# A change to a kernel

A Trainium2 kernel in Tile for eight cores. Each change is traced through the code before it is run; then its result is given, and at the end why.

## The reference

~~~python
import math
import jax, jax.numpy as jnp
from jax import lax
import numpy as np
D_MODEL = 1024
BATCH = 1
SEQ = 512
DEPTH = 1
N_META = 16
ATTN_HEADS = 4
ATTN_HEAD_DIM = 64
ATTN_VALUE_DIM = 2 * ATTN_HEAD_DIM
ATTN_WIDTH = ATTN_HEADS * ATTN_VALUE_DIM
CONV_WIDTH = D_MODEL - ATTN_WIDTH
CONV_K = 3
MIX_WIDTH = ATTN_WIDTH + CONV_WIDTH
IN_PROJ_WIDTH = 3 * ATTN_WIDTH + 3 * CONV_WIDTH
N_EXPERTS = 16
EC_CAPACITY_FACTOR = 2
D_FF_EXPERT = 2 * D_MODEL
ROPE_THETA = 10000.0
Q_BLOCK = 128
NORM_EPS = 1e-6
kernel_name = "hymba_diffattn_shortconv_ec_moe"
def rms_norm(x, g):
    xf = x.astype(jnp.float32)
    y = xf * lax.rsqrt(jnp.mean(xf * xf, axis=-1, keepdims=True) + NORM_EPS)
    return (y * g.astype(jnp.float32)).astype(x.dtype)
def rope_tables(n):
    d = ATTN_HEAD_DIM
    inv_freq = ROPE_THETA ** (-jnp.arange(0, d, 2, dtype=jnp.float32) / d)
    ang = jnp.arange(n, dtype=jnp.float32)[:, None] * inv_freq[None, :]
    ang = jnp.concatenate([ang, ang], axis=-1)
    return jnp.cos(ang), jnp.sin(ang)
def apply_rope(x, cos, sin):
    half = x.shape[-1] // 2
    x1, x2 = x[..., :half], x[..., half:]
    rot = jnp.concatenate([-x2, x1], axis=-1)
    return (x * cos + rot * sin).astype(x.dtype)
def diff_attention_group(q, k, v, lq1, lk1, lq2, lk2, subln_g, lam_init, cos, sin):
    B, L, _ = q.shape
    Lp = cos.shape[0]
    H, d = ATTN_HEADS, ATTN_HEAD_DIM
    pad = Lp - L
    q = jnp.pad(q.reshape(B, L, H, 2, d), ((0, 0), (0, pad), (0, 0), (0, 0), (0, 0)))
    k = jnp.pad(k.reshape(B, L, H, 2, d), ((0, 0), (0, pad), (0, 0), (0, 0), (0, 0)))
    v = jnp.pad(v.reshape(B, L, H, 2 * d), ((0, 0), (0, pad), (0, 0), (0, 0)))
    q = apply_rope(q.transpose(0, 2, 3, 1, 4), cos, sin)
    k = apply_rope(k.transpose(0, 2, 3, 1, 4), cos, sin)
    v32 = v.transpose(0, 2, 1, 3).astype(jnp.float32)
    lam = (jnp.exp(jnp.sum(lq1.astype(jnp.float32) * lk1.astype(jnp.float32)))
           - jnp.exp(jnp.sum(lq2.astype(jnp.float32) * lk2.astype(jnp.float32)))
           + lam_init)
    key_valid = jnp.arange(Lp) < L
    scale = d ** -0.5
    n_blk = Lp // Q_BLOCK
    qb = jnp.moveaxis(q.reshape(B, H, 2, n_blk, Q_BLOCK, d), 3, 0)
    def one_block(qi):
        s = jnp.einsum('bhiqd,bhikd->bhiqk', qi, k,
                       preferred_element_type=jnp.float32) * scale
        s = jnp.where(key_valid, s, jnp.finfo(jnp.float32).min)
        p = jax.nn.softmax(s, axis=-1)
        a = p[:, :, 0] - lam * p[:, :, 1]
        return jnp.einsum('bhqk,bhkv->bhqv', a, v32)
    o = lax.map(one_block, qb)
    o = o.transpose(1, 0, 3, 2, 4).reshape(B, Lp, H, 2 * d)[:, :L]
    o = rms_norm(o, subln_g) * (1.0 - lam_init)
    return o.reshape(B, L, ATTN_WIDTH).astype(q.dtype)
def centred_depthwise_conv(u, w):
    L = u.shape[1]
    half = CONV_K // 2
    up = jnp.pad(u, ((0, 0), (half, half), (0, 0)))
    return sum(w[j] * up[:, j:j + L] for j in range(CONV_K))
def expert_choice_ffn(h, w_router, w_gate, w_up, w_down):
    B, L, D = h.shape
    cap = EC_CAPACITY_FACTOR * L // N_EXPERTS
    def one_group(hs):
        logits = jnp.einsum('ld,de->le', hs, w_router, preferred_element_type=jnp.float32)
        aff = jax.nn.softmax(logits, axis=-1)
        g, idx = lax.top_k(aff.T, cap)
        xg = hs[idx]
        a = jnp.einsum('ecd,edf->ecf', xg, w_gate)
        u = jnp.einsum('ecd,edf->ecf', xg, w_up)
        y = jnp.einsum('ecf,efd->ecd', jax.nn.silu(a) * u, w_down)
        y = y * g[..., None].astype(y.dtype)
        out = jnp.zeros((L, D), y.dtype).at[idx.reshape(-1)].add(y.reshape(-1, D))
        return out.astype(hs.dtype)
    return lax.map(one_group, h)
def setup_float32(seed: int = 0) -> dict:
    key = jax.random.key(0)
    ks = jax.random.split(key, 20)
    f32 = jnp.float32
    nrm = lambda k, shape, s: jax.random.normal(k, shape, f32) * s
    gain = lambda k, shape: 1.0 + 0.02 * jax.random.normal(k, shape, f32)
    return {
        "x": nrm(ks[0], (BATCH, SEQ, D_MODEL), 1.0),
        "meta_tokens": nrm(ks[1], (N_META, D_MODEL), 1.0),
        "mix_norm_g": gain(ks[2], (DEPTH, D_MODEL)),
        "w_in": nrm(ks[3], (DEPTH, D_MODEL, IN_PROJ_WIDTH), D_MODEL ** -0.5),
        "conv_w": nrm(ks[4], (DEPTH, CONV_K, CONV_WIDTH), CONV_K ** -0.5),
        "lambda_q1": nrm(ks[5], (DEPTH, ATTN_HEAD_DIM), 0.1),
        "lambda_k1": nrm(ks[6], (DEPTH, ATTN_HEAD_DIM), 0.1),
        "lambda_q2": nrm(ks[7], (DEPTH, ATTN_HEAD_DIM), 0.1),
        "lambda_k2": nrm(ks[8], (DEPTH, ATTN_HEAD_DIM), 0.1),
        "attn_subln_g": gain(ks[9], (DEPTH, ATTN_VALUE_DIM)),
        "w_out": nrm(ks[10], (DEPTH, MIX_WIDTH, D_MODEL), MIX_WIDTH ** -0.5),
        "ffn_norm_g": gain(ks[11], (DEPTH, D_MODEL)),
        "w_router": nrm(ks[12], (DEPTH, D_MODEL, N_EXPERTS), D_MODEL ** -0.5),
        "w_gate": nrm(ks[13], (DEPTH, N_EXPERTS, D_MODEL, D_FF_EXPERT), D_MODEL ** -0.5),
        "w_up": nrm(ks[14], (DEPTH, N_EXPERTS, D_MODEL, D_FF_EXPERT), D_MODEL ** -0.5),
        "w_down": nrm(ks[15], (DEPTH, N_EXPERTS, D_FF_EXPERT, D_MODEL), D_FF_EXPERT ** -0.5),
        "final_norm_g": gain(ks[16], (D_MODEL,)),
    }
def reference_float32(x, meta_tokens, mix_norm_g, w_in, conv_w, lambda_q1, lambda_k1, lambda_q2,
              lambda_k2, attn_subln_g, w_out, ffn_norm_g, w_router, w_gate, w_up, w_down,
              final_norm_g):
    B = x.shape[0]
    meta = jnp.broadcast_to(meta_tokens.astype(x.dtype)[None], (B, N_META, D_MODEL))
    h = jnp.concatenate([meta, x], axis=1)
    L = h.shape[1]
    Lp = -(-L // Q_BLOCK) * Q_BLOCK
    cos, sin = rope_tables(Lp)
    splits = [ATTN_WIDTH, 2 * ATTN_WIDTH, 3 * ATTN_WIDTH,
              3 * ATTN_WIDTH + CONV_WIDTH, 3 * ATTN_WIDTH + 2 * CONV_WIDTH]
    for l in range(DEPTH):
        lam_init = 0.8 - 0.6 * math.exp(-0.3 * l)
        hn = rms_norm(h, mix_norm_g[l])
        proj = jnp.einsum('bld,dp->blp', hn, w_in[l])
        q, k, v, cx, cb, cc = jnp.split(proj, splits, axis=-1)
        attn = diff_attention_group(q, k, v, lambda_q1[l], lambda_k1[l], lambda_q2[l],
                                    lambda_k2[l], attn_subln_g[l], lam_init, cos, sin)
        conv = cb * centred_depthwise_conv(cc * cx, conv_w[l])
        mixed = jnp.concatenate([attn, conv.astype(attn.dtype)], axis=-1)
        h = h + jnp.einsum('blm,md->bld', mixed, w_out[l])
        h = h + expert_choice_ffn(rms_norm(h, ffn_norm_g[l]), w_router[l], w_gate[l],
                                  w_up[l], w_down[l])
    y = rms_norm(h, final_norm_g)
    return y[:, N_META:, :]
_drawn_inputs = setup_float32
def setup_float32(seed=0):
    import zlib
    import numpy as np
    out = dict(_drawn_inputs(seed))
    spreads = {}
    factors = {'lambda_q1': 8.0,
     'lambda_k2': 2.9,
     'attn_subln_g': 5.13,
     'ffn_norm_g': 4.893,
     'final_norm_g': 2.848}
    for name, (base, spread) in spreads.items():
        noise = np.random.default_rng([zlib.crc32(name.encode()), seed]).standard_normal(out[name].shape)
        drawn = base * np.exp(spread * noise) if base else spread * noise
        out[name] = __import__('jax').numpy.asarray(drawn.astype(out[name].dtype))
    for name, factor in factors.items():
        out[name] = (out[name] * factor).astype(out[name].dtype)
    return out
def setup_inputs():
    return {k: jnp.asarray(v).astype(jnp.bfloat16) for k, v in setup_float32(0).items()}
def reference(**inputs):
    out = reference_float32(**{k: v.astype(jnp.float32) for k, v in inputs.items()})
    return jax.tree.map(lambda v: v.astype(jnp.bfloat16), out)
~~~

## The kernel

This version passes the check below. Parts that the changes do not touch are left out, as marked.

~~~python
import contextlib
import ml_dtypes
import numpy as np
import concourse.bass as bass
from concourse import mybir
from concourse.libnrt import PhysicalAddress, get_dma_mask_from_physical, logical_to_physical_core_id
BF = mybir.dt.bfloat16
F16 = mybir.dt.float16
F32 = mybir.dt.float32
ALU = mybir.AluOpType
ACT = mybir.ActivationFunctionType
AX = mybir.AxisListType
GROUPS = [list(range(8))]
L = 528
CAP = 66
OWN = 64
OT = 80
D = 1024
KT = 8
TILES = [(16, 128), (144, 128), (272, 128), (400, 128), (0, 16)]
HALVES = [(0, 272), (272, 256)]
TINY = 1.5e-38
RING = 14
def input_shard_spec():
    ax = ("core_a", "core_b", "hbm")
    return {
        "w_gate": (None, ax, None, None),
        "w_up": (None, ax, None, None),
        "w_down": (None, ax, None, None),
    }
def _tables():
    j = np.arange(32, dtype=np.float32)
    inv = np.float32(10000.0) ** (-(2.0 * j) / np.float32(64.0))
    ang = np.arange(L, dtype=np.float32)[None, :] * inv.astype(np.float32)[:, None]
    cos = np.cos(ang).astype(np.float32)
    sin = np.sin(ang).astype(np.float32)
    esel = np.zeros((8, 32, 2, 128), dtype=np.float32)
    for c in range(8):
        for q in range(2):
            for z in range(2):
                esel[c, 16 * z + 2 * c + q, q, :] = 1.0
    return np.stack([cos, sin], axis=1), esel
def kernel(tc, ins, outs):
    nc = tc.nc
    V, S, G, T, SP = nc.vector, nc.scalar, nc.gpsimd, nc.tensor, nc.sync
    out = outs[0]
    x = ins["x"][0]
    meta = ins["meta_tokens"]
    w_in = ins["w_in"][0]
    cossin, esel = _tables()
    bf = ml_dtypes.bfloat16
    cs_d = nc.inline_tensor(cossin, name="cossin_tab")
    esel_d = nc.inline_tensor(esel.astype(np.float16), name="esel_tab")
    def sync_dep(a, b):
        tc.add_manual_dep(
            a.ins, b.ins.name,
            mybir.DependencyInfo(mybir.DependencyClass.Sync, mybir.DependencyReason.DATA),
            reason="pace",
        )
    with contextlib.ExitStack() as es:
        cp = es.enter_context(tc.sbuf_pool(name="const", bufs=1))
        ring = es.enter_context(tc.sbuf_pool(name="ring", bufs=RING))
        sp = es.enter_context(tc.sbuf_pool(name="work", bufs=1))
        rp = es.enter_context(tc.sbuf_pool(name="rot", bufs=3))
        rq = es.enter_context(tc.sbuf_pool(name="rq", bufs=4))
        acs = contextlib.ExitStack()
        ps2 = acs.enter_context(tc.psum_pool(name="ps2", bufs=2))
        ps1 = acs.enter_context(tc.psum_pool(name="ps1", bufs=2))
        psa = acs.enter_context(tc.psum_pool(name="psa", bufs=1))
        def big(name, dt=F32, shape=(128, 2, 512)):
            return ps2.tile(list(shape), dt, name=name, tag="big")
        def acc(name, dt=F32, shape=(128, 2, 512)):
            return psa.tile(list(shape), dt, name=name, tag="acc")
        def small(name, shape, dt=F32):
            return ps1.tile(list(shape), dt, name=name, tag="small")
        class Slab:
            def __init__(self, pool, nbytes, name, tag):
                self.ap = pool.tile([128, nbytes // 4], F32, name=name, tag=tag)[:]
                self.pos = 0
            def take(self, shape, dt=F32):
                size = 4 if dt == F32 else 2
                n = int(np.prod(shape[1:])) * size
                w = self.ap[0:shape[0], self.pos // 4:(self.pos + n + 3) // 4]
                self.pos += (n + 3) // 4 * 4
                assert self.pos <= self.ap.shape[1] * 4, (self.pos, self.ap.shape)
                w = w if dt == F32 else w.bitcast(dt)
                w = w[:, 0:n // size]
                if len(shape) == 2:
                    return w
                lab = "abcd"[:len(shape) - 1]
                kw = {ch: v for ch, v in zip(lab, shape[1:])}
                return w.rearrange("p (" + " ".join(lab) + ") -> p " + " ".join(lab), **kw)
        def rtile(name, shape, dt=F32):
            return Slab(rq, 2112, name, "rq").take(shape, dt)
        def fslab(name):
            return Slab(ring, 8192, name, "ring")
        F0, F1, F2, F3, F4, F5, F6 = [fslab(f"F{i}") for i in range(7)]
        T1 = Slab(sp, 16896, "T1a", "T1")
        T2 = Slab(sp, 16384, "T2a", "T2")
        T3 = Slab(sp, 18432, "T3a", "T3")
        T4 = Slab(sp, 10560, "T4a", "T4")
        ms = contextlib.ExitStack()
        ET = mybir.EngineType
        ms.enter_context(tc.manual_schedule(engines={ET.PE, ET.Activation, ET.DVE, ET.Pool, ET.SP}))
        xown = sp.tile([128, KT, OT], BF, name="xown")
        xt = T3.take([128, 5, D], BF)
        wqk = F0.take([128, KT, 2, 64], BF)
        wv = F1.take([128, KT, 128], BF)
        wx = F3.take([128, KT, 3, 64], BF)
        csT = F0.take([128, 2, L])
        cosT, sinT = csT[:, 0, :], csT[:, 1, :]
        ident = cp.tile([128, 128], BF, name="ident")
        gmix = cp.tile([8, 128], BF, name="gmix")
        grow = cp.tile([32, 128], BF, name="grow")
        lamv = cp.tile([1, 4, 64], BF, name="lamv")
        eselT = cp.tile([32, 2, 128], F16, name="eselT")
        gfr = cp.tile([1, D], BF, name="gfr")
        onesr = cp.tile([1, OWN], BF, name="onesr")
        epsT = cp.tile([128, 512], BF, name="epsT")
        iotaT = cp.tile([128, CAP], BF, name="iotaT")
        warm = cp.tile([1, 8], F32, name="warm")
        ss = sp.tile([128, 5], F32, name="ss")
        dm = cp.tile([128, 512], BF, name="dm")
        G.memset(ident[:], 0.0)
        G.affine_select(ident[:], ident[:], [[-1, 128]], ALU.not_equal, 1.0, base=0, channel_multiplier=1)
        V.memset(dm[:], 0.0)
        V.memset(warm[:], 0.0)
        V.memset(ss[:], 1.0)
        V.memset(grow[:], 0.0)
        S.dma_start(out=gmix[:], in_=ins["mix_norm_g"].rearrange("o (k p) -> (o k) p", p=128))
        S.dma_start(out=xt[0:16, 4, :], in_=meta[:, :])
        S.activation(warm[:], warm[:], ACT.Exp)
        for i in range(4):
            SP.dma_start(out=xt[:, i, :], in_=x[128 * i:128 * i + 128, :])
        SP.dma_start(out=csT[0:32], in_=cs_d[:, :, :])
        wo_a = T3.take([128, 4, D], BF)
        wo_c = T2.take([128, 8, D], BF)
        wo = ins["w_out"][0]
        pid = nc.sync.partition_id()
        gid = nc.gpsimd.partition_id()
        def wcol(dst, off, n, mul):
            SP.dma_start(out=dst, in_=w_in[:, bass.ds(mul + off, n)].rearrange("(k p) f -> p k f", p=128))
        wcol(wqk[:, :, 0, :], 0, 64, pid * 64)
        wcol(wqk[:, :, 1, :], 512, 64, pid * 64)
        wcol(wv, 1024, 128, (pid // 2) * 128)
        for b in (2, 0, 1):
            wcol(wx[:, :, b, :], 1536 + 512 * b, 64, pid * 64)
        prev = [SP.dma_start(out=wo_a, in_=wo[0:512, :].rearrange("(h p) d -> p h d", p=128))]
        SP.dma_start(out=grow[17:20, 0:64], in_=ins["conv_w"][0][:, bass.ds(pid * 64, 64)])
        SP.dma_start(out=grow[8:16, :], in_=ins["ffn_norm_g"].rearrange("o (k p) -> (o k) p", p=128))
        SP.dma_start(out=grow[16:17, :], in_=ins["attn_subln_g"][:, :])
        prev.append(SP.dma_start(out=wo_c[0:64], in_=wo[512:1024, :].rearrange("(r p) d -> p r d", p=64)))
        gu = {}
        wdt = {}
        def paced(dst, src):
            d = SP.dma_start(out=dst, in_=src)
            depth = 4 if len(prev) < 2 + 4 * RING else 8
            if len(prev) > depth:
                sync_dep(d, prev[-depth])
            prev.append(d)
        extra = {}
        def load(j):
            e, w = divmod(j, 12)
            if j in (14, 16):
                tag = "T1" if j == 14 else "T3"
                extra[0] = Slab(sp, 16896 if j == 14 else 18432, f"W{j}", tag)
            t = extra[0] if 14 <= j < 18 else Slab(ring, 8192, f"W{j}", "ring")
            if w < 8:
                for nm in ("w_gate", "w_up"):
                    p = gu[nm, e, w] = t.take([128, KT, 256], BF)
                    for hf in range(2):
                        yield
                        paced(p[:, 4 * hf:4 * hf + 4, :],
                              ins[nm][0, e][512 * hf:512 * hf + 512, 256 * w:256 * w + 256].rearrange("(k p) f -> p k f", p=128))
            else:
                q = w - 8
                p = wdt[e, q] = t.take([128, 16, 256], BF)
                for c in range(4):
                    yield
                    paced(p[:, 4 * c:4 * c + 4, :],
                          ins["w_down"][0, e][512 * c:512 * c + 512, 256 * q:256 * q + 256].rearrange("(k p) d -> p k d", p=128))
        def stream():
            for j in range(24):
                yield from load(j)
            while True:
                yield
        pieces = stream()
        next(pieces)
        loaded = [0]
        def load_to(n):
            while loaded[0] < min(int(4 * n), 96):
                next(pieces)
                loaded[0] += 1
        wr16 = rtile("wr16", [16, 64, 16], BF)
        smalls = [
            (wr16, ins["w_router"][0].rearrange("(a p) e -> a p e", p=64)),
            *((lamv[:, i, :], ins[n][:, :]) for i, n in enumerate(("lambda_q1", "lambda_q2", "lambda_k1", "lambda_k2"))),
            (eselT[:], esel_d[bass.ds(pid, 1), :, :, :].rearrange("o p a b -> (o p) a b")),
            (gfr[:], ins["final_norm_g"][None, :]),
        ]
        for i, (dst, src) in enumerate(smalls):
            load_to((i + 2) / 2)
            SP.dma_start(out=dst, in_=src)
        load_to(RING - 7)
        def zero_bank(ap, m, n):
            T.matmul(ap, zz[:, 0:m], zz[:, 0:n], start=True, stop=False)
        zz = cp.tile([128, 400], BF, name="zz")
        neghalf = cp.tile([128, 8], F32, name="neghalf")
        onesf = cp.tile([128, 128], F32, name="onesf")
        onesb = cp.tile([128, 1], BF, name="onesb")
        Kc = cp.tile([128, 4], F32, name="Kc")
        identf = cp.tile([128, 128], F32, name="identf")
        identh = cp.tile([128, 128], F16, name="identh")
        G.memset(neghalf[:], -0.5)
        G.memset(onesb[:], 1.0)
        for i in range(4):
            G.memset(Kc[:, i:i + 1], 511.0 - 128.0 * i)
        V.memset(zz[:], 0.0)
        V.memset(onesr[:], 1.0)
        epsb = cp.tile([128, 1], F32, name="epsb")
        V.memset(epsb[:], 1e-6 / 0.64)
        V.memset(onesf[:], 1.0)
        wqh = F1.take([128, KT, 128], F16)
        wql = F1.take([128, KT, 128], F16)
        qhi = F1.take([128, L], F16)
        wvh = F2.take([128, KT, 128], F16)
        wvl = F2.take([128, KT, 128], F16)
        qlo = F2.take([128, L], BF)
        ksh = F2.take([128, L], F16)
        klsh = F2.take([128, L], BF)
        R2 = F3.take([64, L])
        vh = F3.take([128, 5, 129], F16)
        vl = F3.take([128, 5, 128], F16)
        up = F4.take([64, L + 2])
        ccs = F4.take([64, L])
        cv = F4.take([64, L])
        chl = F4.take([128, 8, OT], F16)
        osb = F5.take([OT, 8, 128])
        Rb = F5.take([128, L])
        wch = F6.take([128, KT, 128], F16)
        wcl = F6.take([128, KT, 128], F16)
        wcc = F6.take([128, KT, 128], F16)
        G.memset(up, 0.0)
        G.memset(ksh, 0.0)
        G.memset(klsh, 0.0)
        G.memset(klsh[32:33, :], 256.0)
        G.memset(vh, 1.0)
        def dummy(t, n, w=512):
            for _ in range(n):
                T.matmul(t[:, 0, 0:w], dm[:, 0:128], dm[:, 0:w], start=True, stop=True)
        dacc = acc("dacc")
        dummy(dacc, 6)
        junk = rtile("junk", [128, D], BF)
        xT = T1.take([128, KT, L], BF)
        rstd = sp.tile([128, 5], F32, name="rstd")
        gm = cp.tile([128, KT], F32, name="gm")
        g1 = cp.tile([128, KT], F32, name="g1")
        g2 = cp.tile([128, KT], F32, name="g2")
        gsplit = [
            lambda: V.tensor_scalar(g2[:], gm[:], 2097153.0, None, op0=ALU.mult),
            lambda: V.tensor_tensor(g1[:], g2[:], gm[:], op=ALU.subtract),
            lambda: V.tensor_tensor(g1[:], g2[:], g1[:], op=ALU.subtract),
            lambda: V.tensor_tensor(g2[:], gm[:], g1[:], op=ALU.subtract),
        ]
        def row_rstd(c):
            G.tensor_scalar(rstd[:, c], ss[:, c], 1.0 / D, 1e-6, op0=ALU.mult, op1=ALU.add)
            G.tensor_tensor(rstd[:, c], rstd[:, c], neghalf[:, c], op=ALU.pow)
        def table_rows(t):
            for n in (32, 64):
                G.tensor_copy(t[n:2 * n], t[0:n])
        gps = big("gps", BF, (128, 8))
        for i in (0, 1, 2, 4, 3):
            t0, n = TILES[i]
            tp = small("tp", [128, KT, 128], BF)
            for k in range(KT):
                T.transpose(tp[:, k, 0:n], xt[:n, i, 128 * k:128 * k + 128], ident[:n, :n])
            if i == 0:
                T.transpose(gps[:, 0:8], gmix[:, :], ident[0:8, 0:8])
            V.tensor_copy(xT[:, :, t0:t0 + n], tp[:, :, 0:n])
            if i == 0:
                V.tensor_copy(gm[:], gps[:, 0:8])
            else:
                gsplit.pop(0)()
            S.activation(junk[:n, :], xt[:n, i, :], ACT.Square, accum_out=ss[:n, i:i + 1])
            dummy(dacc, (0, 1, 1, 4, 1)[i])
        row_rstd(slice(0, 3))
        table_rows(cosT)
        row_rstd(slice(3, 5))
        table_rows(sinT)
        def compare_tables():
            G.iota(iotaT[:], [[1, CAP]], base=0, channel_multiplier=0, allow_small_or_imprecise_dtypes=True)
            G.memset(epsT[:], TINY)
            G.affine_select(epsT[:, 0:128], epsT[:, 0:128], [[1, 128]], ALU.is_gt, 0.0, base=0, channel_multiplier=-1)
            for i in (1, 2, 3):
                e3 = epsT[:, 128 * i:128 * i + 128].rearrange("p (a b) -> p a b", b=16)
                G.affine_select(e3, e3, [[16, 8], [0, 16]], ALU.is_ge, 0.0, base=15, channel_multiplier=-1)
        def qk_split(k):
            src = wqk[:, k].rearrange("p t (h j) -> p t h j", h=2)
            V.tensor_scalar(wqh[:, k].rearrange("p (h t j) -> p t h j", h=2, t=2), src, g1[:, k:k + 1], None, op0=ALU.mult)
            S.activation(wql[:, k].rearrange("p (h t j) -> p t h j", h=2, t=2), src, ACT.Copy, scale=g2[:, k:k + 1])
# ... lines 301 to 303 left out
        def proj1(dst, hb, w, first, last):
            h0, hn_ = HALVES[hb]
            for k in range(KT):
                T.matmul(dst(hb), w[:, k, :], xT[:, k, h0:h0 + hn_], start=(first and k == 0), stop=(last and k == KT - 1))
# ... lines 308 to 349 left out
        mx = sp.tile([128, 5], BF, name="mx")
        def vproj(i):
            t0, n = TILES[i]
            m = 0
            for w in (wvh, wvl):
                for k in range(KT):
                    T.matmul(vps[:n, vsl[i], :], xT[:, k, t0:t0 + n], w[:, k, :], start=(m == 0), stop=(m == 15))
                    m += 1
        def maxpass(i):
            t0, n = TILES[i]
            sps = big("sps")
            for hv in range(2):
                T.matmul(sps[:n, hv, 0:264], qhi[:, t0:t0 + n], ksh[:, 264 * hv:264 * hv + 264], start=True, stop=True)
            V.reduce_max(mx[:n, i:i + 1], sps[:n, :, 0:264], axis=AX.XY)
# ... lines 364 to 392 left out
        for i, (t0, n) in enumerate(TILES):
            hb, c0 = (0, t0) if t0 < 272 else (1, t0 - 272)
            T.matmul(mrow[0:1, hb, c0:c0 + n], mx[:n, i:i + 1], ident[:n, :n], start=True, stop=True)
        for hb, (h0, hn_) in enumerate(HALVES):
            V.tensor_scalar(qhi[32:33, h0:h0 + hn_], mrow[0:1, hb, 0:hn_], -1.0 / 256, None, op0=ALU.mult)
        proj1(xbd, 1, wch, True, False)
        for hb, (h0, hn_) in enumerate(HALVES):
            hs = slice(h0, h0 + hn_)
            S.copy(cv[:, hs], ccps[hb][64:128, 0:hn_])
        G.tensor_copy(xown[:, :, 0:64], xT[:, :, bass.ds(gid * 64 + 16, 64)])
        G.tensor_copy(xown[:, :, 64:80], xT[:, :, 0:16])
        ph = T4.take([128, 5, L], F16)
        pl = T4.take([128, 5, L], F16)
        def oac(i):
            return oA[:, i, :] if i < 3 else oB[:] if i == 3 else o4
        def scores(i):
            t0, n = TILES[i]
            sps = big("sps")
            for hv in range(2):
                cs = slice(264 * hv, 264 * hv + 264)
                T.matmul(sps[:n, hv, 0:264], ksh[:, t0:t0 + n], qlo[:, cs], start=True, stop=False)
                T.matmul(sps[:n, hv, 0:264], ksh[:, t0:t0 + n], qhi[:, cs], start=False, stop=False)
                T.matmul(sps[:n, hv, 0:264], klsh[:, t0:t0 + n], qhi[:, cs], start=False, stop=True)
            pfs[i] = rtile("pf", [128, L])
            two = lambda t: t.rearrange("p (a b) -> p a b", a=2)
            S.activation(two(ph[:n, i, :]), sps[:n, :, 0:264], ACT.Exp, scale=0.125)
            S.activation(two(pfs[i])[:n], sps[:n, :, 0:264], ACT.Exp, scale=0.125)
        pfs = {}
        def pl_sub(i):
            n = TILES[i][1]
            V.tensor_tensor(pl[:n, i, :], pfs[i][:n, :], ph[:n, i, :], op=ALU.subtract)
        def pv_part(i, qi, last=False):
            t0, n = TILES[i]
            q0, qn = TILES[qi]
            o = oac(qi)
            qs = slice(q0, q0 + qn)
            if not last:
                T.matmul(o[:qn], ph[:n, i, qs], vh[:n, i, :], start=False, stop=False)
                T.matmul(o[:qn, 0:128], ph[:n, i, qs], vl[:n, i, :], start=False, stop=False)
            else:
                T.matmul(o[:qn], pl[:n, i, qs], vh[:n, i, :], start=False, stop=(i == 4 and qi in (2, 3, 4)))
        def pv(i):
            for grp in ((0, 1, 2), (3,)) if i == 4 else ((0, 1, 2, 3),):
                for last in (False, True):
                    for qi in grp:
                        pv_part(i, qi, last)
        def cc_evac(hb):
            h0, hn_ = HALVES[hb]
            hs = slice(h0, h0 + hn_)
            V.tensor_tensor(ccs[:, hs], ccps[hb][0:64, 0:hn_], cv[:, hs], op=ALU.add)
            G.tensor_tensor(ccs[:, hs], ccs[:, hs], R2[:, hs], op=ALU.mult)
        def u_evac(hb):
            h0, hn_ = HALVES[hb]
            hs = slice(h0, h0 + hn_)
            V.tensor_tensor(up[:, 1 + h0:1 + h0 + hn_], xbp[0:64, hb, 0:hn_], ccs[:, hs], op=ALU.mult)
        cc_evac(0)
        cc_evac(1)
        scores(0)
        proj1(xbd, 1, wcl, False, True)
        gps2 = small("gps2", [128, 32], BF)
        T.transpose(gps2[:, 0:32], grow[:, :], ident[0:32, 0:32])
        gcol = cp.tile([128, 32], F32, name="gcol")
        V.tensor_copy(gcol[:], gps2[:, 0:32])
        u_evac(0)
        u_evac(1)
        pl_sub(0)
        scores(1)
        oA = small("oA", [128, 3, 129])
        oB = small("oB", [128, 129])
        zero_bank(oA[:].rearrange("p a b -> p (a b)"), 128, 387)
        zero_bank(oB[:], 128, 129)
        pv(0)
        V.tensor_scalar(cv, up[:, 0:L], gcol[0:64, 17:18], None, op0=ALU.mult)
        V.scalar_tensor_tensor(cv, up[:, 1:L + 1], gcol[0:64, 18:19], cv, op0=ALU.mult, op1=ALU.add)
        pl_sub(1)
        scores(2)
        V.scalar_tensor_tensor(cv, up[:, 2:L + 2], gcol[0:64, 19:20], cv, op0=ALU.mult, op1=ALU.add)
        V.tensor_tensor(cv, cv, Rb[0:64, :], op=ALU.mult)
        pv(1)
        wrg = cp.tile([128, KT, 16], F32, name="wrg")
        lprod = cp.tile([1, 2, 64], F32, name="lprod")
        G.tensor_tensor(lprod[:], lamv[:, 0:2, :], lamv[:, 2:4, :], op=ALU.mult)
        for b in range(2):
            G.tensor_copy(wo_c[64:128, 4 * b:4 * b + 4], wo_c[0:64, 4 * b:4 * b + 4])
        lsum = cp.tile([1, 2], F32, name="lsum")
        V.reduce_sum(lsum[:], lprod[:], axis=AX.X)
        lexp = cp.tile([1, 2], F32, name="lexp")
        S.activation(lexp[:], lsum[:], ACT.Exp)
        nlam1 = cp.tile([1, 1], F32, name="nlam1")
        nlam = cp.tile([OT, 1], F32, name="nlam")
        pl_sub(2)
        scores(3)
        for hb, (h0, hn_) in enumerate(HALVES):
            hs = slice(h0, h0 + hn_)
            V.tensor_tensor(ccs[:, hs], xbp[64:128, hb, 0:hn_], cv[:, hs], op=ALU.mult)
        cvx = ccs[:, 16:L].rearrange("p (a b) -> p a b", a=8)
        cvm = ccs[:, 0:16].unsqueeze(1).to_broadcast([64, 8, 16])
        S.copy(chl[0:64, :, 0:64], cvx)
        S.copy(chl[0:64, :, 64:80], cvm)
        V.scalar_tensor_tensor(nlam1[:], lexp[:, 1:2], -0.2, lexp[:, 0:1], op0=ALU.add, op1=ALU.subtract)
        pv(2)
        pl_sub(3)
        scores(4)
        V.tensor_tensor(chl[64:128, :, 0:64], cvx, chl[0:64, :, 0:64], op=ALU.subtract)
        V.tensor_tensor(chl[64:128, :, 64:80], cvm, chl[0:64, :, 64:80], op=ALU.subtract)
        pl_sub(4)
        pv(3)
        o4 = acc("o4", F32, (16, 129))[:]
        zero_bank(o4, 16, 129)
        for i in range(5):
            for last in (False, True):
                pv_part(i, 4, last)
        pv(4)
        T1 = Slab(sp, 16896, "T1b", "T1")
        orx = T1.take([OT, 8, 128])
        crx = T1.take([128, 8, OT], F16)
        rc = sp.tile([128, 5], F32, name="rc")
        om = Slab(rq, 2112, "om", "rq").take([OT, 128])
        with tc.collective(replica_groups=GROUPS, shared_outs=[crx, orx], sems=3) as cc:
            i1 = cc.remote_dma_broadcast_einops(crx, chl, remote_sem=cc.sems[0], rearrange="R p S f -> S p R f")
            cc.wait_inc(cc.sems[0], i1, acquire=[crx])
            osv = osb[0:64].rearrange("p (i h) v -> p i h v", h=2)
            V.reciprocal(rc[0:16, 4:5], o4[0:16, 128:129])
            S.activation(om[64:80], o4[0:16, 0:128], ACT.Copy, scale=rc[0:16, 4:5])
            V.reciprocal(rc[:, 0:3], oA[:, :, 128])
            def o_evac(h):
                hs = slice(64 * h, 64 * h + 64)
                V.tensor_tensor(osv[:, 0:3, h, :], oA[hs, :, 0:128], rc[hs, 0:3].unsqueeze(2).to_broadcast([64, 3, 128]), op=ALU.mult)
            o_evac(0)
            V.reciprocal(rc[:, 3:4], oB[:, 128:129])
            o_evac(1)
            for h in range(2):
                hs = slice(64 * h, 64 * h + 64)
                S.activation(osv[:, 3, h, :], oB[hs, 0:128], ACT.Copy, scale=rc[hs, 3:4])
            i3 = cc.remote_dma_broadcast_einops(orx[64:80], om[64:80], remote_sem=cc.sems[2], repeat="R p f -> S p R f")
            i2 = cc.remote_dma_broadcast_einops(orx[0:64], osb[0:64], remote_sem=cc.sems[1], rearrange="R p S f -> S p R f")
            cc.wait_inc(cc.sems[2], i3, acquire=[orx[64:80]])
            cc.wait_inc(cc.sems[1], i2, acquire=[orx[0:64]])
        S.activation(warm[:], warm[:], ACT.Sqrt)
        load_to(RING)
        hps = [big(f"hps{b}", F32, (128, 4 * OT)) for b in range(2)]
        hpv = lambda dc: hps[dc // 4][:, OT * (dc % 4):OT * (dc % 4) + OT]
        for b in range(2):
            T.matmul(hps[b][:], ident[:], xown[:, 4 * b:4 * b + 4, :].rearrange("p a f -> p (a f)"), start=True, stop=False)
        for dc in range(KT):
            ds = slice(128 * dc, 128 * dc + 128)
            for r in range(8):
                T.matmul(hpv(dc), wo_c[:, r, ds], crx[:, r, :], start=False, stop=False)
        lw = acc("lw")
        lps = lw[0:OT, 0, 256:257]
        T.matmul(lps, onesf[0:1, 0:OT], nlam1[:], start=True, stop=True)
        V.tensor_copy(nlam[:], lps)
        dbig = lw[:, 1:2, :]
        dummy(dbig, 5)
        wrp = lw[:, 0, 0:128].rearrange("p (e k) -> p e k", e=16)
        def router_rows(es):
            for e in es:
                for h in range(2):
                    T.matmul(wrp[64 * h:64 * h + 64, e, :], wr16[:, :, e], ident[0:16, h:16:2], start=True, stop=True)
        router_rows(range(12))
        od = T1.take([OT, 4, 128])
        oh = T1.take([128, 4, OT], F16)
        ol = T1.take([128, 4, OT], F16)
        ov = orx.rearrange("p (h i) v -> p h i v", i=2)
        oss = sp.tile([OT, 4], F32, name="oss")
        junk2 = rtile("junk2", [128, D], BF)
        hnF = Slab(sp, 16384, "T2b", "T2").take([128, 4, D], F16)
        oneh = rtile("oneh", [128, 2, 4, CAP], F16)
        for a in (0, 2):
            V.scalar_tensor_tensor(od[:, a:a + 2], ov[:, a:a + 2, 1, :], nlam[:, 0:1], ov[:, a:a + 2, 0, :], op0=ALU.mult, op1=ALU.add)
            for h in (a, a + 1):
                if a == 0:
                    S.activation(junk2[:OT, 128 * h:128 * h + 128], od[:, h, :], ACT.Square, accum_out=oss[:, h:h + 1])
                else:
                    V.scalar_tensor_tensor(junk2[:OT, 128 * h:128 * h + 128], od[:, h, :], 1.0, od[:, h, :], op0=ALU.mult, op1=ALU.mult, accum_out=oss[:, h:h + 1])
        S.activation(oss[:], oss[:], ACT.Sqrt, scale=1.0 / 128 / 0.64, bias=epsb[:OT, 0:1])
        V.reciprocal(oss[:], oss[:])
        otps = {}
        for a in (0, 2):
            V.tensor_scalar(od[:, a], od[:, a], oss[:, a:a + 1], None, op0=ALU.mult)
            S.activation(od[:, a + 1], od[:, a + 1], ACT.Copy, scale=oss[:, a + 1:a + 2])
            otp = otps[a] = small("otp", [128, 2, OT])
            for h in range(2):
                T.transpose(otp[:, h, :], od[:, a + h, :], identf[:OT, :OT])
        dummy(dbig, 1)
        router_rows(range(12, 16))
        for a in (0, 2):
            otp = otps[a]
            S.activation(oh[:, a:a + 2], otp[:], ACT.Copy, scale=gcol[:, 16:17])
            V.scalar_tensor_tensor(ol[:, a:a + 2], otp[:], gcol[:, 16:17], oh[:, a:a + 2], op0=ALU.mult, op1=ALU.subtract)
            for dc in range(KT):
                ds = slice(128 * dc, 128 * dc + 128)
                for w in (oh, ol):
                    for h in (a, a + 1):
                        T.matmul(hpv(dc), wo_a[:, h, ds], w[:, h, :], start=False, stop=(w is ol and h == 3 and dc in (3, 7)))
        afl = sp.tile([32, L], F16, name="afl")
        afx = afl[:, 16:L].rearrange("q (g r p) -> q g r p", g=4, r=8)
        e2 = contextlib.ExitStack()
        cc = e2.enter_context(tc.collective(replica_groups=GROUPS, shared_outs=[afx, hnF], sems=2))
        V.tensor_tensor(wrg[:].rearrange("p k e -> p e k"), wrp, gcol[:, 8:16].unsqueeze(1).to_broadcast([128, 16, KT]), op=ALU.mult)
        h2T = sp.tile([128, KT, OT], F32, name="h2T")
        h2q = T1.take([128, KT, OT])
        lg = small("lg", [OT, 32])
        ssp = small("ssp", [OT, 32])
        S.activation(warm[:], warm[:], ACT.Exp)
        for b in range(2):
            v = hps[b][:].rearrange("p (a f) -> p a f", f=OT)
            V.tensor_copy(h2T[:, 4 * b:4 * b + 4, :], v)
            S.activation(h2q[:, 4 * b:4 * b + 4, :], v, ACT.Square)
        h2s = sp.tile([128, 2, OT], F32, name="h2s")
        lmx = sp.tile([OT, 1], F32, name="lmx")
        lgm = sp.tile([OT, 16], F32, name="lgm")
        for b in range(2):
            V.reduce_sum(h2s[:, b, :], h2q[:, 4 * b:4 * b + 4, :].rearrange("p a f -> p f a"), axis=AX.X)
        dummy(dbig, 1)
        for dc in range(KT):
            T.matmul(lg[:, 0:16], h2T[:, dc, :], wrg[:, dc, :], start=(dc == 0), stop=(dc == KT - 1))
        for b in range(2):
            T.matmul(ssp[:, 0:1], h2s[:, b, :], onesf[:, 0:1], start=(b == 0), stop=(b == 1))
        V.reduce_max(lmx[:], lg[:, 0:16], axis=AX.X)
        htp = big("htp")
        for dc in range(KT):
            T.transpose(htp[:OWN, dc // 4, 128 * (dc % 4):128 * (dc % 4) + 128], h2T[:, dc, 0:OWN], identf[:])
        dbig = acc("dbig2")
        dummy(dbig, 4)
        hr = sp.tile([OT, 1], F32, name="hr")
        V.tensor_scalar(hr[:], ssp[:, 0:1], 1.0 / D, 1e-6, op0=ALU.mult, op1=ALU.add)
        G.tensor_tensor(hr[:], hr[:], neghalf[:OT, 0:1], op=ALU.pow)
        V.tensor_scalar(lgm[:], lg[:, 0:16], lmx[:, 0:1], None, op0=ALU.subtract)
        aex = sp.tile([OT, 16], F32, name="aex")
        asum = sp.tile([OT, 1], F32, name="asum")
        S.activation(aex[:], lgm[:], ACT.Exp, scale=hr[:], accum_out=asum[:])
        arc = sp.tile([OT, 1], F32, name="arc")
        V.reciprocal(arc[:], asum[:])
        arcs = sp.tile([OT, 1], F32, name="arcs")
        a2 = sp.tile([OT, 2, 16], F16, name="a2")
        V.tensor_scalar(arcs[:], arc[:], 1024.0, None, op0=ALU.mult)
        V.tensor_scalar(a2[:, 0, :], aex[:], arc[:, 0:1], 1024.0, op0=ALU.mult, op1=ALU.mult)
        V.scalar_tensor_tensor(a2[:, 1, :], aex[:], arcs[:, 0:1], a2[:, 0, :], op0=ALU.mult, op1=ALU.subtract)
        afp = small("afp", [32, OT], F16)
        T.transpose(afp[:], a2[:].rearrange("p a b -> p (a b)"), identh[:OT, :OT])
        afT = sp.tile([32, OWN], F16, name="afT")
        V.tensor_copy(afT[:], afp[:, 0:OWN])
        V.tensor_copy(afl[:, 0:16], afp[:, OWN:OT])
        gf = sp.tile([OWN, D], BF, name="gf")
        gfp = big("gfp")
        for b in range(2):
            T.matmul(gfp[:OWN, b, :], onesr[:], gfr[:, 512 * b:512 * b + 512], start=True, stop=True)
            V.tensor_copy(gf[:, 512 * b:512 * b + 512], gfp[:OWN, b, :])
        load_to(18)
        hn = rtile("hn", [OWN, D], F16)
        for b in range(2):
            S.activation(hn[:, 512 * b:512 * b + 512], htp[:OWN, b, :], ACT.Copy, scale=hr[:OWN])
        h2N = sp.tile([OWN, D], F32, name="h2N")
        S.copy(h2N[:], htp[:OWN].rearrange("p a b -> p (a b)"))
        S.activation(warm[:], warm[:], ACT.Silu)
        xg = []
        def gather(e, gps_):
            for dc in range(KT):
                for g in range(4):
                    T.matmul(
                        gps_[dc // 4][:, CAP * (dc % 4):CAP * (dc % 4) + CAP], hnF[:, g, 128 * dc:128 * dc + 128],
                        oneh[:, e, g, :], start=(g == 0), stop=(g == 3),
                    )
        def gather_evac(e, gps_):
            xge = sp.tile([128, KT, CAP], BF, name=f"xg{e}")
            for b in range(2):
                V.tensor_tensor(
                    xge[:, 4 * b:4 * b + 4, :], gps_[b].rearrange("p (a f) -> p a f", a=4),
                    gcol[:, 8 + 4 * b:12 + 4 * b].unsqueeze(2).to_broadcast([128, 4, CAP]), op=ALU.mult,
                )
            xg.append(xge)
        hTs = []
        one = small
        def gate_up(e, fb):
            gp = one("gup", [128, 4, CAP])
            for q, nm in enumerate(("w_gate", "w_up")):
                for c in range(2):
                    for k in range(KT):
                        T.matmul(gp[:, 2 * q + c, :], gu[nm, e, fb][:, k, 128 * c:128 * c + 128], xg[e][:, k, :], start=(k == 0), stop=(k == KT - 1))
            sg = rp.tile([128, 2, CAP], F32, name="sg")
            S.activation(sg[:], gp[:, 0:2, :], ACT.Silu)
            V.tensor_tensor(hTs[e][:, 2 * fb:2 * fb + 2, :], gp[:, 2:4, :], sg[:], op=ALU.mult)
        DM = (4, 2, 2, 1, 0, 2, 2)
        with e2:
            i1 = cc.remote_dma_broadcast_einops(afx, afT[:], remote_sem=cc.sems[0], repeat="R q (g p) -> S q g R p", sizes={"g": 4})
            i2 = cc.remote_dma_broadcast_einops(hnF, hn, remote_sem=cc.sems[1], repeat="R (g p) f -> S (R p) g f", sizes={"g": 4})
            cc.wait_inc(cc.sems[0], i1, acquire=[afx])
            cc.wait_inc(cc.sems[1], i2, acquire=[hnF])
            rkt = acc("rkt")
            dacc2 = rkt[:, 1:2, :]
            dummy(dacc2, DM[0])
            cps = small("cps", [128, 40])
            cpa = cps[:, 0:8].rearrange("p (i j) -> p i j", j=2)
            for i in range(4):
                T.matmul(cpa[:, i, :], afl[:, 16 + 128 * i:144 + 128 * i], eselT[:, :, 0], start=True, stop=True)
            for j in range(2):
                T.matmul(cps[:, 8 + 16 * j:24 + 16 * j], eselT[:, j, :], afl[:, 0:16], start=True, stop=True)
            rpss = [big("rps0", F32, (128, 512)), small("rps1", [128, 512])]
            for j in range(2):
                T.matmul(rpss[j][:], eselT[:, j, :], afl[:, 16:L], start=True, stop=True)
            acm = sp.tile([128, 40], F32, name="acm")
            V.tensor_copy(acm[:], cps[:])
            acol = acm[:, 0:8].rearrange("p (i j) -> p i j", j=2)
            mcm = rtile("mcm", [128, 2, 4, 17])
            for j in range(2):
                G.tensor_copy(mcm[:, j, :, 16], Kc[:])
            kcm = sp.tile([128, 2, 4], F32, name="kcm")
            for j in range(2):
                for i in range(4):
                    G.tensor_scalar(mcm[:, j, i, 0:16], acm[:, 8 + 16 * j:24 + 16 * j], acol[:, i, j:j + 1], None, op0=ALU.is_ge)
            cmp_ = Slab(sp, 10560, "T4b", "T4").take([128, 2, 4, 512], BF)
            rs = sp.tile([128, 2, 4], F32, name="rs")
            rsh = sp.tile([128, 2, 4], F16, name="rsh")
            rkb = sp.tile([128, 2, 4], BF, name="rkb")
            def rank_cmp(j, i):
                w = 512 - 128 * i
                V.scalar_tensor_tensor(
                    cmp_[:, j, i, 0:w], rpss[j][:, 128 * i:512], acol[:, i, j:j + 1], epsT[:, 0:w],
                    op0=ALU.subtract, op1=ALU.is_lt, accum_out=rs[:, j, i:i + 1],
                )
            def rank_add(j, i):
                for g in range(i + 1, 4):
                    c0 = 128 * (g - i)
                    T.matmul(rkps[j][:, g:g + 1], cmp_[:, j, i, c0:c0 + 128], onesb[:], start=False, stop=False)
            def rank_sum(j):
                T.matmul(rkps[j], identh[:], rsh[:, j, :], start=False, stop=True)
                V.tensor_copy(rkb[:, j, :], rkps[j])
                V.tensor_tensor(
                    oneh[:, j], iotaT[:, 0:CAP].unsqueeze(1).to_broadcast([128, 4, CAP]),
                    rkb[:, j, :].unsqueeze(2).to_broadcast([128, 4, CAP]), op=ALU.is_equal,
                )
            rkps = [rkt[:, 0, 4 * j:4 * j + 4] for j in range(2)]
            zero_bank(rkps[0], 128, 4)
            xg0p = [big(f"xg0p{b}", F32, (128, 4 * CAP))[:] for b in range(2)]
            dummy(dacc2, DM[1])
            for i in range(4):
                rank_cmp(0, i)
                rank_add(0, i)
                if i < 3:
                    dummy(dacc2, DM[2 + i])
            V.reduce_sum(kcm[:, 0], mcm[:, 0], axis=AX.X)
            V.tensor_tensor(rsh[:, 0, :], kcm[:, 0], rs[:, 0, :], op=ALU.subtract)
            rank_sum(0)
            dummy(dacc2, DM[5])
            gather(0, xg0p)
            for i in range(3):
                rank_cmp(1, i)
            dummy(dacc2, DM[6])
            gather_evac(0, xg0p)
            rank_cmp(1, 3)
# ... lines 744 to 755 left out
        def bank(tag, shape, dt=F32, name=None):
            return psn.tile(list(shape), dt, name=name or tag, tag=tag)
        def one(name, shape, dt=F32):
            return psm.tile(list(shape), dt, name=name, tag="one")
# ... lines 760 to 767 left out
        E = cslab.take([128, 4, 128], BF)
# ... lines 769 to 771 left out
        cq = sp.tile([OWN, 4], F32, name="cq")
        c3 = sp.tile([OWN, 1], F32, name="c3")
        V.memset(cq[:, 3:4], 1e-6)
        cols = sp.tile([OWN, 1], F32, name="cols")
        fr = sp.tile([OWN, 1], F32, name="fr")
# ... lines 777 to 779 left out
        eye = sp.tile([128, 16], F32, name="eye")
# ... lines 781 to 787 left out
        def down(e, q, mid=None):
            yT = yTs[e, q] = rp.tile([128, 2, CAP], BF, name="yT")
            ytp = one("ytp", [128, 2, CAP])
            for dc in range(2):
                if dc == 1 and mid:
                    mid()
                for fc in range(16):
                    T.matmul(ytp[:, dc, :], wdt[e, q][:, fc, 128 * dc:128 * dc + 128], hTs[e][:, fc, :], start=(fc == 0), stop=(fc == 15))
            V.tensor_copy(yT[:], ytp[:])
        def rows(e, q):
            ytr = bank("ytr", (CAP, 256), BF)
            for dc in range(2):
                T.transpose(ytr[:, 128 * dc:128 * dc + 128], yTs[e, q][:, dc, :], ident[:])
            V.tensor_copy(yS[e][0:CAP, 256 * q:256 * q + 256], ytr[:])
        rv = {}
        ct = {}
        def scatter(q, e, gs=range(4)):
            n = 1 if q == 3 else 2
            for g in gs:
                if e == 0 and g % n == 0:
                    tag = (("ctA", "ctB"), ("ctC", "cm2"), ("cm01", "one"), ("ctC", "cm2", "cm01", "one"))[q][g // n]
                    t = one(f"ct{q}", [128, n, 256]) if tag == "one" else bank(tag, (128, n, 256), F32, f"ct{q}")
                    ct.setdefault(q, []).append(t)
                T.matmul(
                    ct[q][g // n][:, g % n, :], sT[:, e, g, :], yS[e][:, 256 * q:256 * q + 256],
                    start=(e == 0 and g % n == 0), stop=(e == 1 and g % n == n - 1),
                )
        def evac_a(q):
            V.tensor_scalar(csb[q][:, 0:2, :], ct[q][0][:], 1.0 / 1024, None, op0=ALU.mult)
        def send(q):
            cs = csb[q]
            def put(g0, g1, sem):
                i1 = cc.remote_dma_broadcast_einops(rv[q][:, g0:g1], cs[:, g0:g1], remote_sem=cc.sems[sem], rearrange="R (S p) g f -> S (R p) g f")
                cc.wait_inc(cc.sems[sem], i1, acquire=[rv[q][:, g0:g1]])
# ... lines 822 to 830 left out
        def reduce_bank(q, t):
            cmt[q] = t[:]
            cm[q] = t[0:OWN]
        def reduce(q):
            for g in range(4):
                T.matmul(cmt[q], E[:, g, :], rv[q][:, g, :], start=(g == 0 and q < 2), stop=(g == 3))
        def preload(q, t):
            reduce_bank(q, t)
            zero_bank(t[:], 128, 256)
            S.copy(cm[q], h2N[:, 256 * q:256 * q + 256])
        def free(n):
            load_to(RING + 6 + max(0, n - 2))
# ... lines 843 to 871 left out
            def finish(q):
                qs = slice(256 * q, 256 * q + 256)
                if q < 2:
                    V.tensor_tensor(hA[:, qs], cm[q], h2N[:, qs], op=ALU.add)
                if q == 1:
                    V.scalar_tensor_tensor(jk2, hA[:, qs], 1.0 / 1024, hA[:, qs], op0=ALU.mult, op1=ALU.mult, accum_out=cq[:, 1:2])
                else:
                    S.activation(jk[:, 256 * (q // 2):256 * (q // 2) + 256], cm[q] if q else hA[:, qs], ACT.Square, scale=1.0 / 32, accum_out=c3[:] if q == 3 else cq[:, q:q + 1])
                if q >= 2:
                    V.tensor_tensor(hG[:, qs], cm[q], gf[:, qs], op=ALU.mult)
                if q == 2:
                    V.reduce_sum(cols[:], cq[:], axis=AX.X)
# ... lines 884 to 897 left out
            def last(c):
                for fc in range(4 * c, 4 * c + 4):
                    for h in range(2):
                        T.matmul(y3[h][:], hTs[1][:, fc, :], wdt[1, 3][:, fc, 128 * h:128 * h + 128], start=(fc == 0), stop=(fc == 15))
# ... lines 902 to 952 left out
        with tc.If(pid == 0):
            SP.dma_start(out=o2[:, 0, :], in_=fo[:])
            SP.dma_start(out=o2[:, 1:8, q3], in_=fall[:, 1:8, q3])
            for rs in (slice(1, 3), *parts[1:]):
                SP.dma_start(out=o2[:, rs, rest], in_=fall[:, rs, rest])
~~~

## The check

Each version is built for the chip and then run in the instruction-level simulator with its race detector on. The run must end, and the outputs must be finite and agree with the reference within bounds. A version can fail by a data race, a semaphore race, a deadlock, NaN or inf, wrong values, a read of memory that it has not written, or a refusal by the build. The simulator fills memory that was never written with NaN and refuses most reads of bytes that still belong to an earlier tile. Tile gives a tile its slot at its first write; tiles of one tag take their slots in the order in which the code first writes them, while other ready work may be reordered; a deadlock over slots is found when the kernel is built.

## Change 1, to the kernel above

~~~diff
--- before.py
+++ after.py
@@ -132,7 +132,7 @@
         S.activation(warm[:], warm[:], ACT.Exp)
         for i in range(4):
             SP.dma_start(out=xt[:, i, :], in_=x[128 * i:128 * i + 128, :])
-        SP.dma_start(out=csT[0:32], in_=cs_d[:, :, :])
+        V.memset(csT[0:32], 0.5); SP.dma_start(out=csT[0:32, :, 0:49], in_=cs_d[:, :, 0:49])
         wo_a = T3.take([128, 4, D], BF)
         wo_c = T2.take([128, 8, D], BF)
         wo = ins["w_out"][0]
~~~

### Trace

1. The diff has one hunk. The full load of `csT[0:32]` from `cs_d[:, :, :]` becomes two instructions. The first is `V.memset(csT[0:32], 0.5)` on VectorE, fp32, 32 partitions by 2 by 528. The second is `SP.dma_start(out=csT[0:32, :, 0:49], in_=cs_d[:, :, 0:49])`, issued from SP. The buffer is slab F0 of the ring pool. No PSUM bank, pool tag or hand-written semaphore changes.

2. Shapes. `cossin` is `np.stack([cos, sin], axis=1)` with cos of [32, 528], so `cs_d` is [32, 2, 528]. `cs_d[:, :, 0:49]` is [32, 2, 49], and `csT[0:32, :, 0:49]` is also [32, 2, 49]. The two sides match and both are fp32. Each row holds 49 × 4 = 196 contiguous bytes, with 32 × 2 = 64 runs per side. That is legal for a DMA, and the descriptor count is far below the limit that the Trainium skill gives for SP.

3. Space in F0. `wqk` takes 8·2·64·2 = 2048 bytes, and `csT` takes 2·528·4 = 4224 bytes. The sum is 6272 of 8192, and nothing grows. The memset covers bytes 2048 to 6271 of partitions 0 to 31, disjoint from `wqk`. VectorE may write SBUF in fp32, so the operand is legal.

4. Does the memset race with the DMA? Both write columns 0 to 48 of each table. The memset is traced first, and Tile records the write-after-write pair on the same tile, so the DMA waits for the memset's semaphore. The order is the one wanted: the fill first, then the table's first 49 columns. Manual scheduling keeps program order on each engine, while semaphores between engines still come from tracked accesses. This closes as no race.

5. Does the new wait form a cycle? On VectorE the memset follows `V.memset(dm[:], 0.0)`, `V.memset(warm[:], 0.0)`, `V.memset(ss[:], 1.0)` and `V.memset(grow[:], 0.0)`, none of which waits on SP. SP issues the four `xt` loads and then this DMA, which waits on VectorE. VectorE has nothing earlier that needs SP. F0's first write was formerly the `csT` DMA and is now the memset. F0 is still the first of the ring tag to be written, since `wqk`, `wv` and `wx` are loaded afterwards by `wcol`. No cycle arises.

6. What does the table hold after both? Columns 0 to 48 hold the true cos and sin for positions 0 to 48. Columns 49 to 527 hold 0.5 in both tables, since the DMA stops at 49. Does a later line fill them? The only later printed writer is `table_rows`: `G.tensor_copy(t[n:2 * n], t[0:n])` for n of 32 and 64, which copies partitions 0-31 to 32-63 and then 0-63 to 64-127. It spreads the 0.5 to all 128 partitions. Every byte is written, so there is no NaN.

7. Do positions past 48 matter? L is 528, and `csT` has L columns. The first 16 are meta tokens and positions 16 to 527 are the 512 tokens of x. Hence 479 of 528 positions take cos = sin = 0.5. The lines that apply the tables lie in the omitted stretch before `mx`. `cosT` and `sinT` are defined and spread for q and k, and the reference's `apply_rope` needs cos and sin at every position. The scores run over all of `qhi[:, t0:t0 + n]` and `ksh`, so those columns are live.

8. Could the error cancel? With c = s = 0.5 at both q and k, the rotation becomes a fixed 45 degree turn scaled by 0.7071, the same at each position. Between two such positions the score is 0.5·(q·k) without rotation, where the reference has the dot product rotated by the relative position. For j = 0 the angle is one radian per position, so the true score is unrelated in its fast frequencies and twice as large in its slow ones. The softmax weights change for nearly all rows.

9. How far does it reach the output? The score of a head has a standard deviation near 1 after 0.125·q·k, since q and k are near unit variance over 64 dims. Attention therefore changes in its weights by tens of percent. `a = p0 - lam*p1` is then normalised by `rms_norm(o, subln_g)`, with `attn_subln_g` scaled by 5.13 and then by 0.8. The small attention output is thus enlarged to about 4 per element, against h near 1. A wrong direction there is not damped but fed through `w_out` into h, the router logits and the top-k. The expert choice then differs for many tokens too.

10. Finite values: exp uses the row maximum put into `qhi[32:33]`, computed from the same q and k, so smaller scores bring no overflow. Norms keep their epsilon. No inf or NaN is indicated.

11. Weighing: build, ordering and coverage of the bytes all close. The one certain fault, on every schedule, is the 0.5 in columns 49 to 527 of both rope tables, which no printed line overwrites. Attention carries it, enlarged by the sub-layer norm, into all tokens. The forecast is a run that ends with finite outputs beyond the bounds.

Verdict before the run: it gives wrong values (chance of passing: 3 in 100).

### Result

The version gave wrong values.

~~~text
AssertionError: relative error 1.275044e+00 > 2e-2
assert 1.2750444819788445 < 0.02
~~~

## Why change 1 failed

Another version passed the same check. Against the failing version:

~~~diff
--- before.py
+++ after.py
@@ -132,7 +132,7 @@
         S.activation(warm[:], warm[:], ACT.Exp)
         for i in range(4):
             SP.dma_start(out=xt[:, i, :], in_=x[128 * i:128 * i + 128, :])
-        V.memset(csT[0:32], 0.5); SP.dma_start(out=csT[0:32, :, 0:49], in_=cs_d[:, :, 0:49])
+        SP.dma_start(out=csT[0:32], in_=cs_d[:, :, :])
         wo_a = T3.take([128, 4, D], BF)
         wo_c = T2.take([128, 8, D], BF)
         wo = ins["w_out"][0]
@@ -550,6 +550,7 @@
                 for h in range(2):
                     T.matmul(wrp[64 * h:64 * h + 64, e, :], wr16[:, :, e], ident[0:16, h:16:2], start=True, stop=True)
         router_rows(range(12))
+        dummy(dbig, 2)
         od = T1.take([OT, 4, 128])
         oh = T1.take([128, 4, OT], F16)
         ol = T1.take([128, 4, OT], F16)
~~~

`V.memset(csT[0:32], 0.5)` fills both rope tables with 0.5, and the DMA after it loads only `cs_d[:, :, 0:49]`. Columns 49 to 527, which is 479 of the L = 528 positions, keep cos = sin = 0.5. The one later printed writer, `table_rows`, copies those rows to partitions 32 to 127 and so spreads the constant.

The rope-application lines are left out, but `cosT` and `sinT` exist for them, and the reference rotates q and k at every position. With 0.5 in both tables, every position past 48 gets the same turn of 45 degrees, scaled by 0.7071. Scores between two such positions lose their dependence on distance and are halved relative to an unrotated product. Softmax, the sub-layer norm, the router and the output follow. The message gives only the end of it: relative error 1.275 against 2e-2. The change touches no other data and the version with the full load passes, so the error comes through the tables; only its path through the left-out lines is inferred.

Hunk 1 restores `SP.dma_start(out=csT[0:32], in_=cs_d[:, :, :])`, which loads all 528 columns. This cures the fault rather than silencing the check. Hunk 2 adds `dummy(dbig, 2)`, two matmuls into `lw[:, 1:2, :]`, which no printed line reads; the first kernel passes without it, so it plays no part in the cure.

The rule comes from the code: the reference's `apply_rope` needs the true table at each position. A chip would compute the same wrong numbers, since the arithmetic depends on no checker rule (not run).

The trace in hindsight. The forecast was right, and steps 6 and 7 decided it: the DMA stops at 49 and no printed line refills columns 49 to 527.

Step 3 holds on recount: `Slab.take` starts at `self.pos`, and F0 gives out `wqk` first, so `csT` begins at byte 2048 and ends at 6271. 

Step 7 rested on left-out lines for the use of the tables. The sizes in step 9, such as "tens of percent", were estimates; the result settles only that the total error is far past the bound. The result also settles the doubts over race, cycle and NaN in steps 4, 5 and 10: the build passed, and the run reached the comparison with no race reported and a finite error.

To carry over. When a load of a constant table is cut to a slice behind a fill value, compare the slice's bound with the range of positions that later lines use: the fill makes the bytes finite and written, not right.
